# A change to a kernel

A Trainium2 kernel in Tile. Each change is traced through the code before it is run; then its result is given, and at the end why.

## The inputs

From the reference program:

~~~python
D_MODEL = 1024
BATCH = 1
SEQ = 256
DEPTH = 1
GRID_W = 64
DA_HEADS = 4
DA_HEAD_DIM = 64
DA_V_DIM = 2 * DA_HEAD_DIM
DA_WIDTH = DA_HEADS * DA_V_DIM
Q_BLOCK = 128
ROPE_THETA = 10000.0
NA_HEADS = 8
NA_HEAD_DIM = 64
NA_WIDTH = NA_HEADS * NA_HEAD_DIM
NA_KH_MAX = 8
NA_KW = 16
N_BRANCHES = 2
IN_COLS = 3 * DA_WIDTH + 3 * NA_WIDTH + N_BRANCHES * D_MODEL
IN_SPLITS = (DA_WIDTH, 2 * DA_WIDTH, 3 * DA_WIDTH,
             3 * DA_WIDTH + NA_WIDTH, 3 * DA_WIDTH + 2 * NA_WIDTH,
             3 * DA_WIDTH + 3 * NA_WIDTH)
N_EXPERTS = 32
TOP_K = 4
D_EXPERT = 1024
SWIGLU_ALPHA = 1.702
SWIGLU_LIMIT = 7.0
MOE_BLOCK = 256
LN_EPS = 1e-5
RMS_EPS = 1e-5
DEEPNORM_ALPHA = (2 * DEPTH) ** 0.25
DEEPNORM_BETA = (8 * DEPTH) ** -0.25
kernel_name = "hybrid_diffattn_natten_moe_deepnorm"
_drawn_inputs = setup_inputs
def setup_inputs(seed: int = 0) -> dict:
    key = jax.random.key(seed)
    ks = jax.random.split(key, 24)
    L = DEPTH
    f32 = jnp.float32
    def nrm(k, shape, s):
        return jax.random.normal(k, shape, f32) * s
    col_scale = jnp.concatenate([
        jnp.ones((2 * DA_WIDTH,), f32), jnp.full((DA_WIDTH,), DEEPNORM_BETA, f32),
        jnp.ones((2 * NA_WIDTH,), f32), jnp.full((NA_WIDTH,), DEEPNORM_BETA, f32),
        jnp.ones((N_BRANCHES * D_MODEL,), f32)])
    return {
        "x": nrm(ks[0], (BATCH, SEQ, D_MODEL), 1.0),
        "w_in": nrm(ks[1], (L, D_MODEL, IN_COLS), D_MODEL ** -0.5) * col_scale,
        "b_in": nrm(ks[2], (L, IN_COLS), 0.02),
        "lambda_q1": nrm(ks[3], (L, DA_HEAD_DIM), 0.1),
        "lambda_k1": nrm(ks[4], (L, DA_HEAD_DIM), 0.1),
        "lambda_q2": nrm(ks[5], (L, DA_HEAD_DIM), 0.1),
        "lambda_k2": nrm(ks[6], (L, DA_HEAD_DIM), 0.1),
        "subln_g": 1.0 + nrm(ks[7], (L, DA_V_DIM), 0.02),
        "rpb": nrm(ks[8], (L, NA_HEADS, 2 * NA_KH_MAX - 1, 2 * NA_KW - 1), 0.02),
        "w_branch_da": nrm(ks[9], (L, DA_WIDTH, D_MODEL), DA_WIDTH ** -0.5),
        "w_branch_na": nrm(ks[10], (L, NA_WIDTH, D_MODEL), NA_WIDTH ** -0.5),
        "w_out": nrm(ks[11], (L, D_MODEL, D_MODEL), D_MODEL ** -0.5) * DEEPNORM_BETA,
        "ln1_g": 1.0 + nrm(ks[12], (L, D_MODEL), 0.02),
        "ln1_b": nrm(ks[13], (L, D_MODEL), 0.02),
        "w_router": nrm(ks[14], (L, D_MODEL, N_EXPERTS), D_MODEL ** -0.5),
        "b_router": nrm(ks[15], (L, N_EXPERTS), 0.01),
        "w_mlp1": nrm(ks[16], (L, N_EXPERTS, D_MODEL, 2 * D_EXPERT), D_MODEL ** -0.5),
        "b_mlp1": nrm(ks[17], (L, N_EXPERTS, 2 * D_EXPERT), 0.02),
        "w_mlp2": nrm(ks[18], (L, N_EXPERTS, D_EXPERT, D_MODEL), D_EXPERT ** -0.5) * DEEPNORM_BETA,
        "b_mlp2": nrm(ks[19], (L, N_EXPERTS, D_MODEL), 0.02),
        "ln2_g": 1.0 + nrm(ks[20], (L, D_MODEL), 0.02),
        "ln2_b": nrm(ks[21], (L, D_MODEL), 0.02),
    }
def setup_inputs(seed=0):
    import zlib
    import numpy as np
    out = dict(_drawn_inputs(seed))
    spreads = {}
    factors = {'lambda_q1': 4.462,
     'lambda_k1': 3.372,
     'lambda_q2': 47.733,
     'subln_g': 4.156,
     'rpb': 48.772,
     'b_router': 3.014,
     'b_mlp1': 8.0,
     'b_mlp2': 6.504,
     'ln2_g': 8.718,
     'ln2_b': 8.107}
    for name, (base, spread) in spreads.items():
        noise = np.random.default_rng([zlib.crc32(name.encode()), seed]).standard_normal(out[name].shape)
        drawn = base * np.exp(spread * noise) if base else spread * noise
        out[name] = __import__('jax').numpy.asarray(drawn.astype(out[name].dtype))
    for name, factor in factors.items():
        out[name] = (out[name] * factor).astype(out[name].dtype)
    return out
~~~

## The kernel

This version passes the check below. Parts that the changes do not touch are left out, as marked.

~~~python
import math
from contextlib import ExitStack
import concourse.bass as bass
import concourse.tile as tile
from concourse import mybir
from concourse._compat import with_exitstack
from concourse.masks import make_identity
F32 = mybir.dt.float32
F32R = mybir.dt.float32r
I32 = mybir.dt.int32
AF = mybir.ActivationFunctionType
ALU = mybir.AluOpType
AX = mybir.AxisListType
T = 256
D = 1024
NE = 32
CAP = 64
RING = 5
SPL = 2
ALPHA = 2.0 ** 0.25
LN_EPS = 1e-5
LAM_INIT = 0.8 - 0.6 * math.exp(-0.3 * 0)
LIMIT = 7.0
SIG = 1.702
NEG = -1.0e30
@with_exitstack
def block_kernel(ctx: ExitStack, tc: tile.TileContext, x, xT, w_in, cols_in, b_v, lam_v,
                 rpbx, w_da, w_na, w_out, ln1_g, ln1_b, w_router, b_router,
                 w1, b1, w2, b2, ln2_g, ln2_b, consts, out):
    nc = tc.nc
    keep = ctx.enter_context(tc.tile_pool(name="keep", bufs=1))
    ringp = ctx.enter_context(tc.tile_pool(name="ring", bufs=RING))
    splp = ctx.enter_context(tc.tile_pool(name="spl", bufs=SPL))
    big = ctx.enter_context(tc.tile_pool(name="big", bufs=1))
    pp = ctx.enter_context(tc.tile_pool(name="pp", bufs=1, space=bass.MemoryType.PSUM))
    def act(o, i, f=AF.Copy, **kw):
        return nc.scalar.activation(o, i, f, **kw)
    def tt(o, a, b, op):
        return nc.vector.tensor_tensor(out=o, in0=a, in1=b, op=op)
    def bc(src, parts=128):
        n = src.shape[-1]
        return bass.AP(tensor=src.tensor, offset=src.offset, ap=[[0, parts], [1, n]])
    chunks = []
    for g in range(10):
        for s in range(2):
            chunks.append((w_in[s * 512:(s + 1) * 512, g * 512:(g + 1) * 512]
                           .rearrange("(k p) c -> p k c", p=128), 4))
    for half in range(2):
        for w in (w_da, w_na):
            chunks.append((w[:, half * 512:(half + 1) * 512].rearrange("(k p) c -> p k c", p=128), 4))
    for s in range(4):
        chunks.append((w_out[s * 256:(s + 1) * 256, :].rearrange("(k p) c -> p k c", p=128), 2))
    N1 = len(chunks)
    def m1c(e, u):
        return w1[e, u * 256:(u + 1) * 256, :].rearrange("(p r) c -> p r c", p=128)
    def m2c(e, u):
        return w2[e, u * 512:(u + 1) * 512, :].rearrange("(p k) c -> p k c", p=128)
    seq = []
    for e in range(NE + 1):
        if e < NE:
            seq += [("m1", e, c) for c in range(8)]
        if e:
            seq += [("m2", e - 1, c) for c in range(4)]
    queue = list(range((N1 + len(seq)) // 2))
    ring = {}
    home = {}
    def spl_tile():
        return splp.tile([128, 4096], F32, name="ring2", tag="sp")
    def ring_tile():
        return ringp.tile([128, 4096], F32, name="ring")
    def feed(where=ring_tile):
        if not queue:
            return
        u = queue.pop(0)
        t = where()
        home[u] = where
        for s in range(2):
            ring[2 * u + s] = t[:, s * 2048:(s + 1) * 2048]
        if 2 * u < N1:
            for i in (2 * u, 2 * u + 1):
                src, k = chunks[i]
                v = ring[i].rearrange("p (k c) -> p k c", k=k)
                if i == 0:
                    for j in range(4):
                        nc.sync.dma_start(v[:, j], src[:, j])
                        load_x(j)
                elif i < 3:
                    for j in range(2):
                        nc.sync.dma_start(v[:, 2 * j:2 * j + 2], src[:, 2 * j:2 * j + 2])
                else:
                    nc.sync.dma_start(v, src)
            return
        kind, e, c = expert_unit(u)
        if kind == "m1":
            nc.sync.dma_start(t.rearrange("p (r c) -> p r c", r=2), m1c(e, c // 2))
        else:
            v, src = t.rearrange("p (k c) -> p k c", k=4), m2c(e, c // 2)
            n = 2 if e == NE - 1 else 4
            for k in range(0, 4, n):
                nc.sync.dma_start(v[:, k:k + n], src[:, k:k + n])
    def expert_unit(u):
        return seq[2 * u - N1]
    half = [None]
    lnt = []
    def feed_half(s):
        if s == 0:
            half[0] = queue.pop(0) if queue else None
        u = half[0]
        if u is None:
            return
        home[u] = "half"
        kind, e, c = expert_unit(u)
        t = ring[2 * u + s] = big.tile([128, 2048], F32, name="ring5", tag=("nh", "xl")[s])
        if kind == "m1":
            nc.sync.dma_start(t, m1c(e, c // 2)[:, s])
        else:
            nc.sync.dma_start(t.rearrange("p (k c) -> p k c", k=2), m2c(e, c // 2)[:, 2 * s:2 * s + 2])
    def refill(i):
        where = home[i // 2]
        if where == "half":
            feed_half(i % 2)
        elif i % 2:
            if not queue and where is not ring_tile and not lnt:
                load_ln2(where())
            else:
                feed(where)
    parts = {}
    def split_tile():
        t = splp.tile([128, 2, 2, 1024], F32R, name="sp", tag="sp")
        return [[t[:, u, n] for n in range(2)] for u in range(2)]
    def split(i):
        if i < N1 and (i, 0) not in parts:
            t = split_tile()
            for u in range(2):
                s = ring[i][:, u * 1024:(u + 1) * 1024]
                ws = t[u]
                act(ws[0], s)
                tt(ws[1], s, ws[0].bitcast(F32), ALU.subtract)
                k = chunks[i][1] // 2
                parts[i, u] = [w.rearrange("p (k c) -> p k c", k=k) for w in ws]
    def wsplit(i):
        k = chunks[i][1] // 2
        p = [parts.pop((i, u)) for u in range(2)]
        return [lambda r, cols=slice(None), n=n: p[r // k][n][:, r % k, cols] for n in range(2)]
    ident = keep.tile([128, 128], F32, name="ident")
    lstrict = keep.tile([128, 128], F32, name="lstrict")
    ones = keep.tile([128, 128], F32, name="ones")
    eps = keep.tile([128, 1], F32, name="eps")
    warm = keep.tile([128, 1], F32, name="warm")
    maskM = keep.tile([128, 2, NE], F32, name="maskM")
    gates = keep.tile([128, 2, NE], F32, name="gates")
    posm = keep.tile([128, 2, NE], F32, name="posm")
    most = keep.tile([1, 1], I32, name="most")
    wr = keep.tile([128, 8, NE], F32, name="wr")
    br = keep.tile([1, 2, NE], F32, name="br")
    gbx = keep.tile([128, 2, 8], F32, name="gbx")
    make_identity(nc, ident)
    nc.vector.memset(ones, 1.0)
    nc.vector.memset(eps, LN_EPS)
    act(warm, eps, AF.Exp)
    nc.gpsimd.affine_select(out=lstrict, in_=ones, compare_op=ALU.is_gt, fill=0.0, base=0,
                            pattern=[[1, 128]], channel_multiplier=-1)
    def preload(f, after):
        act(warm[0:1], after, f, scale=0.0, bias=eps[0:1])
    after = {}
    def at(key, f, *a):
        after.setdefault(key, []).append((f, a))
    def run_after(key):
        for f, a in after.pop(key, ()):
            f(*a)
    p1_scope = ctx.enter_context(ExitStack())
    p1 = p1_scope.enter_context(tc.tile_pool(name="p1", bufs=1))
    xTt = big.tile([128, 8, T], F32, name="xTt", tag="an")
    col = keep.tile([128, 57], F32, name="col")
    binT, gcol, g1col, b1col = col[:, 0:40], col[:, 40:41], col[:, 41:49], col[:, 49:57]
    cst = p1.tile([128, 2 * T + 64], F32, name="cst")
    cs = cst[:, 0:2 * T].rearrange("p (a t) -> p a t", a=2)
    msk = cst[:, 2 * T:]
    lamt = p1.tile([128, 4, 64], F32, name="lamt")
    def load_x(q):
        nc.sync.dma_start(xTt[:, 2 * q:2 * q + 2],
                          xT[256 * q:256 * q + 256, :].rearrange("(k p) t -> p k t", p=128))
    p = pp.tile([128, 512], F32, name="tp", bufs=1)
    for j in range(10):
        nc.tensor.matmul(p[:, 0:128], lhsT=ones, rhs=ones, start=True, stop=True)
    bv = [p1.tile([128, 1, 512], F32, name="bv", tag="nb", bufs=3) for j in range(2)]
    for i in range(RING):
# ... lines 188 to 195 left out
    XH = big.tile([128, 8, T], F32R, name="XH", tag="xh")
    XL = big.tile([128, 8, T], F32R, name="XL", tag="xl")
# ... lines 198 to 207 left out
    nlam = p1.tile([128, 1], F32, name="nlam")
    lt = p1.tile([128, 2, 64], F32, name="lt")
    ls = p1.tile([128, 2], F32, name="ls")
    def neg_lam():
        tt(lt[:, 0], lamt[:, 0], lamt[:, 1], ALU.mult)
        tt(lt[:, 1], lamt[:, 2], lamt[:, 3], ALU.mult)
        nc.vector.tensor_reduce(out=ls, in_=lt, axis=AX.X, op=ALU.add)
        act(ls, ls, AF.Exp)
        tt(nlam, ls[:, 1:2], ls[:, 0:1], ALU.subtract)
        nc.vector.tensor_scalar(nlam, nlam, -LAM_INIT, None, op0=ALU.add)
        nc.vector.tensor_scalar(gcol, gcol, 1.0 - LAM_INIT, None, op0=ALU.mult)
    qq = big.tile([128, 2, 8, T], F32, name="qq", tag="qq")
    qk_da, qk_na = qq[:, 0], qq[:, 1]
    vv = big.tile([128, 2, 2, 512], F32, name="vv", tag="v")
    vt = [vv[:, j] for j in range(2)]
    pj = {}
    def proj_t(i):
        g, s = divmod(i, 2)
        wh, wl = wsplit(i)
        if s == 0:
            pj[g] = pp.tile([128, 4, T], F32, name="pj", bufs=2)
        for k in range(4):
            kk = s * 4 + k
            for c in range(4):
                cc = slice(c * 128, (c + 1) * 128)
                for j, (a, b) in enumerate(((wh, XH), (wl, XH), (wh, XL))):
                    nc.tensor.matmul(pj[g][:, c], lhsT=a(k, cc), rhs=b[:, kk],
                                     start=(kk == 0 and j == 0 and c % 2 == 0),
                                     stop=(kk == 7 and j == 2), skip_group_check=True)
    def proj_v(i):
        g, s = divmod(i, 2)
        wh, wl = wsplit(i)
        if s == 0:
            pj[g] = pp.tile([128, 2, 512], F32, name="pj", bufs=2)
        for k in range(4):
            kk = s * 4 + k
            for h in range(2):
                hh = slice(h * 128, (h + 1) * 128)
                for j, (a, b) in enumerate(((XH, wh), (XH, wl), (XL, wh))):
                    nc.tensor.matmul(pj[g][:, h], lhsT=a[:, kk, hh], rhs=b(k),
                                     start=(kk == 0 and j == 0), stop=(kk == 7 and j == 2),
                                     skip_group_check=True)
    def evac_t(g, dst, f=AF.Identity):
        for c in range(4):
            act(dst[:, c], pj[g][:, c], f, bias=binT[:, 4 * g + c:4 * g + c + 1])
    def rope(dst, g):
        cb = cs[:, 0:1].to_broadcast([128, 2, T])
        for u in range(2):
            qb = p1.tile([128, 2, T], F32, name="qb", tag="pr", bufs=2)
# ... lines 257 to 259 left out
            tm = p1.tile([128, 2, T], F32, name="tm", tag="w", bufs=2)
            for r in range(4):
                a, b = 32 * r, 32 * (r ^ 1)
                tt(tm[b:b + 32], qb[a:a + 32], cs[a:a + 32, 1:2].to_broadcast([32, 2, T]), ALU.mult)
            d = dst[:, 2 * u:2 * u + 2]
            tt(d, qb, cb, ALU.mult)
            tt(d, d, tm, ALU.add)
    def evac_v(g, j):
        tt(vt[j], pj[g], bv[j].to_broadcast([128, 2, 512]), ALU.add)
    SC, W, WT = {}, {}, {}
    aTsq = big.tile([128, 2, 4, T], F32, name="aTsq", tag="nh")
    aT, sq = aTsq[:, 0], aTsq[:, 1]
    PV = {}
    def da_scores(h):
        for c in range(2):
            SC[h, c] = pp.tile([128, 2, T], F32, name="sc", bufs=2)
        for q in range(2):
            for c in range(2):
                cc = slice(c * 64, (c + 1) * 64)
                nc.tensor.matmul(SC[h, c][:, q], lhsT=qk_da[cc, h, q * 128:(q + 1) * 128],
                                 rhs=qk_da[cc, 4 + h, :], start=True, stop=True)
    def da_softmax(h):
        pr = {}
        sms = {}
        for c in range(2):
            sc = SC.pop((h, c))
            sm = sms[c] = p1.tile([128, 4, 2], F32, name="sm", bufs=4)
            nc.vector.tensor_reduce(out=sm[:, 0], in_=sc, axis=AX.X, op=ALU.max)
            nc.vector.tensor_scalar(sm[:, 1], sm[:, 0], -0.125, None, op0=ALU.mult)
            pr[c] = p1.tile([128, 2, T], F32, name="pr", bufs=2)
# ... lines 290 to 293 left out
        W[h] = p1.tile([128, 2, T], F32, name="w", bufs=2)
# ... lines 295 to 299 left out
    def w_transpose(key):
        w = W.pop(key)
        tp = pp.tile([128, 2, T], F32, name="tp", bufs=1)
        for q in range(2):
            for k in range(2):
                nc.tensor.transpose(tp[:, k, q * 128:(q + 1) * 128], w[:, q, k * 128:(k + 1) * 128], ident)
        WT[key] = p1.tile([128, 2, T], F32, name="wt", bufs=2)
        act(WT[key], tp)
    def da_pv(h):
        wt = WT.pop(h)
        pv = pp.tile([128, T], F32, name="pv", bufs=1)
        for k in range(2):
            nc.tensor.matmul(pv, lhsT=vt[0][:, k, h * 128:(h + 1) * 128], rhs=wt[:, k],
                             start=(k == 0), stop=(k == 1))
        act(aT[:, h], pv)
        act(sq[:, h], aT[:, h], AF.Square)
    AA = big.tile([128, 2, 4, T], F32R, name="AA", tag="an")
    AH, AL = AA[:, 0], AA[:, 1]
    def da_norm(u):
        hh = slice(2 * u, 2 * u + 2)
        ms = pp.tile([128, 2, T], F32, name="tp", bufs=1)
        nc.tensor.matmul(ms, lhsT=ones, rhs=sq[:, hh], start=True, stop=True)
        rs = p1.tile([128, 2, T], F32, name="tm", tag="w", bufs=2)
        act(rs, ms, AF.Sqrt, scale=1.0 / 128.0, bias=eps)
        nc.vector.reciprocal(out=rs, in_=rs)
        nc.vector.scalar_tensor_tensor(out=rs, in0=aT[:, hh], scalar=gcol, in1=rs,
                                       op0=ALU.mult, op1=ALU.mult)
        act(AH[:, hh], rs)
        tt(AL[:, hh], rs, AH[:, hh].bitcast(F32), ALU.subtract)
    NB = {}
    def na_bias(h):
        NB[h] = p1.tile([128, 2, T], F32, name="nb", bufs=3)
        nc.sync.dma_start(NB[h], rpbx[h].rearrange("(q p) k -> p q k", p=128))
        v = NB[h].rearrange("p q (r c) -> p (q r) c", c=64)
        nc.gpsimd.tensor_tensor(out=v, in0=v, in1=msk[:, None, :].to_broadcast([128, 8, 64]), op=ALU.add)
    def na_scores(p):
        for s in range(2):
            SC["n", 2 * p + s] = pp.tile([128, 2, T], F32, name="sc", bufs=2)
        for q in range(2):
            for s in range(2):
                rr = slice(s * 64, s * 64 + 64)
                nc.tensor.matmul(SC["n", 2 * p + s][:, q], lhsT=qk_na[rr, p, q * 128:(q + 1) * 128],
                                 rhs=qk_na[rr, 4 + p, :], start=True, stop=True)
    def na_softmax(h):
        sc = SC.pop(("n", h))
        nb = NB.pop(h)
        s = p1.tile([128, 2, T], F32, name="pr", bufs=2)
        nc.vector.scalar_tensor_tensor(out=s, in0=sc, scalar=0.125, in1=nb, op0=ALU.mult, op1=ALU.add)
        sm = p1.tile([128, 4, 2], F32, name="sm", bufs=4)
        nc.vector.tensor_reduce(out=sm[:, 0], in_=s, axis=AX.X, op=ALU.max)
        nc.vector.tensor_scalar(sm[:, 1], sm[:, 0], -1.0, None, op0=ALU.mult)
        w = p1.tile([128, 2, T], F32, name="w", bufs=2)
# ... lines 352 to 357 left out
    NN = []
    def na_alloc():
        n = big.tile([128, 2, 4, T], F32R, name="NN", tag="nh")
        NN.extend((n[:, 0], n[:, 1]))
    def na_pv(p):
        wt = [WT.pop(("n", 2 * p + s)) for s in range(2)]
        pv = pp.tile([128, T], F32, name="pv", bufs=1)
        for k in range(2):
            for s in range(2):
                h = 2 * p + s
                nc.tensor.matmul(pv[s * 64:s * 64 + 64], lhsT=vt[1][:, k, h * 64:(h + 1) * 64], rhs=wt[s][:, k],
                                 start=(k == 0), stop=(k == 1), skip_group_check=True)
        act(NN[0][:, p], pv)
        tt(NN[1][:, p], pv, NN[0][:, p].bitcast(F32), ALU.subtract)
    G = {}
    YB = {}
    MT = {}
    def gate_alloc(n):
        G[n] = qq[:, "ab".index(n)]
    def gate(n, g, half, f):
        evac_t(g, G[n][:, 4 * half:4 * half + 4], f)
    def branch(i):
        half, n = divmod(i - 20, 2)
        wh, wl = wsplit(i)
        h_, l_ = ((AH, AL), NN)[n]
        y = pp.tile([128, 4, T], F32, name="pj", bufs=2)
        YB[half, n] = y
        for c in range(4):
            cc = slice(c * 128, (c + 1) * 128)
            for k in range(4):
                for j, (a, b) in enumerate(((wh, h_), (wl, h_), (wh, l_))):
                    nc.tensor.matmul(y[:, c], lhsT=a(k, cc), rhs=b[:, k],
                                     start=(k == 0 and j == 0 and c % 2 == 0),
                                     stop=(k == 3 and j == 2), skip_group_check=True)
    def gate_a(half):
        y = YB[half, 0]
        for u in range(2):
            g = slice(4 * half + 2 * u, 4 * half + 2 * u + 2)
            tt(G["a"][:, g], G["a"][:, g], y[:, 2 * u:2 * u + 2], ALU.mult)
    def merge(half):
        y = YB[half, 1]
        if half == 0:
            MT["h"] = big.tile([128, 8, T], F32R, name="MH", tag="xh")
            MT["l"] = big.tile([128, 8, T], F32R, name="ML", tag="xl")
        gb = G["b"]
        for u in range(2):
            g = slice(4 * half + 2 * u, 4 * half + 2 * u + 2)
            tt(gb[:, g], gb[:, g], y[:, 2 * u:2 * u + 2], ALU.mult)
            tt(gb[:, g], gb[:, g], G["a"][:, g], ALU.add)
            act(MT["h"][:, g], gb[:, g])
            tt(MT["l"][:, g], gb[:, g], MT["h"][:, g].bitcast(F32), ALU.subtract)
    OUT = {}
    def outproj(steps):
        ws = {s: wsplit(24 + s) for s in steps}
        if 0 in steps:
            for t in range(2):
                for h in range(2):
                    nm = ("sc", "sc", "tp", "pv")[2 * t + h]
                    OUT[t, h] = pp.tile([128, 512], F32, name=nm, bufs=2 if nm == "sc" else 1)
        for t in range(2):
            tk = slice(t * 128, (t + 1) * 128)
            for h in range(2):
                hs = slice(h * 512, (h + 1) * 512)
                for s in steps:
                    wh, wl = ws[s]
                    for k in range(2):
                        kk = 2 * s + k
                        for j, (a, b) in enumerate(((MT["h"], wh), (MT["h"], wl), (MT["l"], wh))):
                            nc.tensor.matmul(OUT[t, h], lhsT=a[:, kk, tk], rhs=b(k, hs),
                                             start=(kk == 0 and j == 0), stop=(kk == 7 and j == 2),
                                             skip_group_check=True)
    late = {}
    def late_loads():
        late["x"] = big.tile([128, 2, D], F32, name="xres", tag="an")
        nc.sync.dma_start(late["x"], x.rearrange("(q p) d -> p q d", p=128))
    def router_loads():
        nc.sync.dma_start(wr, w_router.rearrange("(k p) e -> p k e", p=128))
        nc.sync.dma_start(br[:, 0], b_router.rearrange("(o e) -> o e", o=1))
        for j, src in enumerate((ln1_g, ln1_b)):
            nc.gpsimd.dma_start(gbx[:, j].rearrange("p (c r) -> p c r", r=2), src.rearrange("(c p r) -> p c r", p=128, r=2))
    def router_fold():
        p = pp.tile([128, 512], F32, name="tp", bufs=1)
        for k in range(8):
            nc.tensor.matmul(p[0:1, 0:NE], lhsT=b1col[:, k:k + 1], rhs=wr[:, k], start=(k == 0), stop=(k == 7))
        tt(br[:, 1], br[:, 0], p[0:1, 0:NE], ALU.add)
        tt(wr, wr, g1col.rearrange("p (k o) -> p k o", o=1).to_broadcast([128, 8, NE]), ALU.mult)
    at(2, rope, qk_da[:, 0:4], 0)
    at(5, neg_lam)
# ... lines 446 to 457 left out
    at(12, na_alloc)
    for p, i in enumerate((12, 13, 15, 16)):
        for h in (2 * p, 2 * p + 1):
            at(i - 2, na_bias, h)
# ... lines 462 to 481 left out
    for i in range(N1):
        if i + 1 < N1:
            split(i + 1)
        if i < 20:
# ... lines 486 to 492 left out
        refill(i)
        if i == N1 - 1:
            feed_half(1)
            for j in range(SPL):
                feed(spl_tile)
        run_after(i)
        if i == 18:
            p1_scope.close()
            p2 = ctx.enter_context(tc.tile_pool(name="p2", bufs=1))
            p2b = ctx.enter_context(tc.tile_pool(name="p2b", bufs=1))
            last = ctx.enter_context(tc.tile_pool(name="last", bufs=1))
            feed(lambda: last.tile([128, 4096], F32, name="ring4"))
        if i == 23:
            feed_half(0)
            feed(lambda: big.tile([128, 4096], F32, name="ring3", tag="qq"))
    slot = p2.tile([128, CAP], F32, name="slot")
    slotp = p2.tile([128, 1], F32, name="slotp")
    stack = p2.tile([128, NE], F32R, name="stack")
    for j in range(2):
        nc.gpsimd.iota(slotp[j * CAP:(j + 1) * CAP], pattern=[[0, 1]], base=1, channel_multiplier=1,
                       allow_small_or_imprecise_dtypes=True)
    for j in range(3):
        nc.vector.tensor_copy(stack[j * NE:(j + 1) * NE], ident[:NE, :NE])
    nc.gpsimd.iota(slot, pattern=[[1, CAP]], base=1, channel_multiplier=0,
                   allow_small_or_imprecise_dtypes=True)
    order = ctx.enter_context(ExitStack())
    order.enter_context(tc.manual_schedule())
    xn = late["x"]
    st = [keep.tile([128, 2, 6], F32, name="bnst", bufs=2) for t in range(2)]
    mv = [keep.tile([128, 4], F32, name="bnmv", bufs=2) for t in range(2)]
    def cut(h):
        return slice(h * 512, (h + 1) * 512)
    def residual(t, h):
        v = xn[:, t, cut(h)]
        nc.vector.scalar_tensor_tensor(out=v, in0=v, scalar=ALPHA, in1=OUT[t, h], op0=ALU.mult, op1=ALU.add)
        nc.vector.bn_stats(out=st[t][:, h, :], in_=v)
    def normal(t):
        m = mv[t]
        nc.vector.bn_aggr(out=m[:, 0:2], in_=st[t])
        act(m[:, 2:3], m[:, 1:2], AF.Sqrt, bias=eps)
        nc.vector.reciprocal(out=m[:, 3:4], in_=m[:, 2:3])
        for h in range(2):
            v = xn[:, t, cut(h)]
            nc.vector.tensor_scalar(v, v, m[:, 0:1], m[:, 3:4], op0=ALU.subtract, op1=ALU.mult)
    x1T = big.tile([128, 8, T], F32, name="x1T", tag="xh")
    lgs = {}
    def turn(t):
        pt = [pp.tile([128, 4, 128], F32, name="sc", bufs=2) for u in range(2)]
        for u in range(2):
            for k in range(4):
                nc.tensor.transpose(pt[u][:, k], xn[:, t, (4 * u + k) * 128:(4 * u + k + 1) * 128], ident)
            act(x1T[:, 4 * u:4 * u + 4, t * 128:(t + 1) * 128], pt[u])
    def logits(t):
        pl = lgs[t] = pp.tile([128, 512], F32, name=("tp", "pv")[t], bufs=1)
        for k in range(8):
            nc.tensor.matmul(pl[:, 0:NE], lhsT=x1T[:, k, t * 128:(t + 1) * 128], rhs=wr[:, k], start=(k == 0), stop=False)
        nc.tensor.matmul(pl[:, 0:NE], lhsT=ones[0:1], rhs=br[:, 1], start=False, stop=True)
    m8s = {}
    def choose(t):
        pl = lgs[t][:, 0:NE]
        m8 = m8s[t] = keep.tile([128, 8], F32, name="m8", bufs=2)
        nc.vector.max(out=m8, in_=pl)
        lr = keep.tile([128, NE], F32, name="lr", bufs=2)
        top = keep.tile([128, 8], F32, name="top", bufs=2)
        nc.vector.memset(top[:, 4:8], -3.0e38)
        nc.vector.tensor_copy(top[:, 0:4], m8[:, 0:4])
        nc.vector.match_replace(out=lr, in_to_replace=top, in_values=pl, imm_value=-3.4e38)
        tt(maskM[:, t], lr, pl, ALU.not_equal)
    def keep_logits(t):
        lg = keep.tile([128, NE], F32, name="lg", bufs=2)
        nm = keep.tile([128, 2], F32, name="nm", bufs=2)
        nc.vector.tensor_copy(lg, lgs[t][:, 0:NE])
        nc.vector.tensor_scalar(nm[:, 0:1], m8s[t][:, 0:1], -1.0, None, op0=ALU.mult)
        lgs[t] = lg, nm
    PC = {}
    def count(t):
        PC[t] = pp.tile([128, 512], F32, name="sc", bufs=2)
        if t == 1:
            nc.tensor.matmul(PC[t][:, 0:NE], lhsT=ones, rhs=maskM[:, 0], start=True, stop=False)
        nc.tensor.matmul(PC[t][:, 0:NE], lhsT=lstrict, rhs=maskM[:, t], start=(t == 0), stop=True)
    def place(t):
        nc.vector.scalar_tensor_tensor(out=posm[:, t], in0=PC[t][:, 0:NE], scalar=1.0, in1=maskM[:, t],
                                       op0=ALU.add, op1=ALU.mult)
    def softmax_gates():
        for t in range(2):
            lg, nm = lgs[t]
            ex = keep.tile([128, NE], F32, name="ex", bufs=2)
# ... lines 580 to 582 left out
            nc.vector.reciprocal(out=nm[:, 1:2], in_=nm[:, 1:2])
            nc.vector.tensor_scalar(gates[:, t], ex, nm[:, 1:2], None, op0=ALU.mult)
            if t == 1:
                preload(AF.Sigmoid, ex[0:1, 0:1])
        pn = pp.tile([128, 512], F32, name="pv", bufs=1)
        for t in range(2):
            nc.tensor.matmul(pn[0:1, 0:NE], lhsT=ones[:, 0:1], rhs=maskM[:, t], start=(t == 0), stop=(t == 1))
        cmax = keep.tile([1, 1], F32, name="cmax")
        nc.vector.tensor_reduce(out=cmax, in_=pn[0:1, 0:NE], axis=AX.X, op=ALU.max)
        nc.vector.tensor_copy(most, cmax)
    P, XS, HP, HS, OP, AS, GT, GS = {}, {}, {}, {}, {}, {}, {}, {}
    xs = []
    def gather_alloc(g):
        if not xs:
            xs.append(big.tile([128, 2, 8, 2, CAP], F32, name="XS", tag="xh"))
        P[g] = p2.tile([128, 2, 2, CAP], F32, name="P", tag="P", bufs=1)
        XS[g] = xs[0][:, g % 2]
    def pick(g, ts=slice(0, 2)):
        v = posm[:, ts, 2 * g:2 * g + 2].rearrange("p t (e o) -> p t e o", o=1)
        n = slot.rearrange("p (o u c) -> p o u c", o=1, u=1)
        shape = [128, v.shape[1], 2, CAP]
        return tt(P[g][:, ts], n.to_broadcast(shape), v.to_broadcast(shape), ALU.is_equal)
    def gather(g, k0):
        px = pp.tile([128, 2, 2, CAP], F32, name="pv" if k0 % 4 else "tp", bufs=1)
        for u in range(2):
            k = k0 + u
            for t in range(2):
                v = xn[:, t].rearrange("q (c p r) -> q c r p", p=128, r=2)[:, k // 2, k % 2]
                nc.tensor.matmul(px[:, u], lhsT=v, rhs=P[g][:, t], start=(t == 0), stop=(t == 1))
        for u in range(2):
            k = k0 + u
            act(XS[g][:, k], px[:, u], AF.Identity, scale=gbx[:, 0, k:k + 1], bias=gbx[:, 1, k:k + 1])
    rows = p2.tile([128, 512], F32R, name="rows")
    def token_rows():
        z = p2b.tile([128, 2, 3, NE], F32, name="z", tag="gl", bufs=2)
        hi = z[:, :, 0].bitcast(F32R)
        nc.vector.tensor_copy(hi, gates)
        tt(z[:, :, 1], gates, z[:, :, 0], ALU.subtract)
        nc.vector.tensor_copy(z[:, :, 2], posm)
        nc.vector.memset(rows[0:64, 256:512].bitcast(F32), 0.0)
        nc.vector.memset(rows[64:96, 0:256].bitcast(F32), 0.0)
        return z
    def token_rows_turn(z):
        p = pp.tile([128, 2, 128], F32, name="pv", bufs=1)
        for t in range(2):
            nc.tensor.transpose(p[0:96, t], z[:, t].rearrange("p a e -> p (a e)"), ident)
        v = p.rearrange("p t n -> p (t n)")
        act(rows[0:64, 0:256], v[0:64])
        act(rows[64:96, 256:512], v[64:96])
    def onehot(e):
        p = pp.tile([128, 512], F32, name="pv", bufs=1)
        nc.tensor.matmul(p, lhsT=stack[0:96, e:e + 1].to_broadcast([96, 128]), rhs=rows[0:96], start=True, stop=True)
        GT[e] = p2b.tile([128, 256], F32R, name="GT", bufs=2)
        nc.vector.tensor_scalar(GT[e], p[:, 256:512], slotp[:, 0:1], None, op0=ALU.is_equal)
        GS[e] = keep.tile([128, 1], F32, name="GS", bufs=3)
        w = p2b.tile([128, 4 * CAP], F32, name="as", bufs=2)
        nc.vector.scalar_tensor_tensor(out=w, in0=GT[e].bitcast(F32), scalar=1.0, in1=p[:, 0:256], op0=ALU.mult,
                                       op1=ALU.mult, accum_out=GS[e])
    bT = []
    def bias_load():
        bT.append(big.tile([64, 1024], F32, name="b1r", tag="v"))
        nc.gpsimd.dma_start(bT[0], b1.rearrange("e (h n) -> (e h) n", h=2))
        bT.append(p2.tile([128, 2, 8, NE], F32, name="bT", bufs=1))
    def bias_turn(s):
        v = bT[0].rearrange("r (p j k s) -> r s k j p", j=2, k=2, s=2)
        p = pp.tile([128, 2, 2, NE, 2], F32, name="sc", bufs=2)
        for k in range(2):
            for j in range(2):
                nc.tensor.transpose(p[:, k, j].rearrange("p e h -> p (e h)"), v[:, s, k, j], ident[:64, :64])
        v = p.rearrange("p k j e h -> p (k j) e h")
        for h in range(2):
            act(bT[1][:, h, 4 * s:4 * s + 4], v[:, :, :, h])
    hsas = []
    def m1(i, e, c):
        if c == 0:
            for h in range(2):
                HP[h] = pp.tile([128, 512], F32, name="sc", bufs=2)
        w = ring[i].rearrange("q (h p j n) -> q h j p n", h=2, j=2, n=4)
        for h in range(2):
            for j in range(2):
                nc.tensor.matmul(HP[h][j * CAP:(j + 1) * CAP], lhsT=XS[e // 2][:, c, e % 2], rhs=w[:, h, j],
                                 start=(c == 0), stop=(c == 7), skip_group_check=True)
        refill(i)
        if c == 7:
            if not hsas:
                hsas.append(big.tile([128, 4, 512], F32, name="hsas", tag="v"))
# ... lines 669 to 671 left out
    def activate(e):
        AS[e] = hsas[0][:, 2 + e % 2].rearrange("p (a k c) -> p a k c", a=4, k=2)
        w = []
        for h in range(2):
            v = HS[e][:, h].rearrange("q (p k s) -> q s k p", k=2, s=2)
            nm = "sc" if e else ("tp", "pv")[h]
            p = pp.tile([128, 2, 2, 128], F32, name=nm, bufs=2 if e else 1)
            for s in range(2):
                for k in range(2):
                    nc.tensor.transpose(p[:, s, k], v[:, s, k], ident)
            gl = p2b.tile([128, 2, 4 * CAP], F32, name="gl", bufs=2)
            b = bT[1][:, h, :, e:e + 1].to_broadcast([128, 8, CAP])
            tt(gl.rearrange("p s (k c) -> p (s k) c", c=CAP), p.rearrange("p s k (j c) -> p (s k j) c", c=CAP), b,
               ALU.add)
            g, l = gl[:, 0], gl[:, 1]
            s = p2b.tile([128, 4 * CAP], F32, name="as", bufs=2)
            nc.vector.tensor_scalar(g, g, LIMIT, None, op0=ALU.min)
            act(s, g, AF.Sigmoid, scale=SIG)
            nc.vector.tensor_scalar(l, l, -LIMIT, LIMIT, op0=ALU.max, op1=ALU.min)
            w.append((g, l, s))
# ... lines 692 to 699 left out
    def m2(i, e, c):
        if c == 0:
            OP[e] = pp.tile([128, 512], F32, name="tp", bufs=1)
        for k in range(2):
            for j in range(2):
                n = k * 1024 + j * 512
                nc.tensor.matmul(OP[e][j * CAP:(j + 1) * CAP], lhsT=AS[e][:, c, k], rhs=ring[i][:, n:n + 512],
                                 start=(c + k == 0), stop=(c == 3 and k == 1), skip_group_check=True)
        refill(i)
        if c == 3:
            gate_o(e)
    OHL = {}
    def gate_o(e):
        oh = p2b.tile([128, 512], F32R, name="oh", bufs=1)
        ol = p2b.tile([128, 512], F32R, name="ol", bufs=1)
        act(oh, OP[e], scale=GS[e])
        nc.vector.scalar_tensor_tensor(out=ol, in0=OP[e], scalar=GS[e], in1=oh.bitcast(F32),
                                       op0=ALU.mult, op1=ALU.subtract)
        OHL[e] = oh, ol
    def combine(e):
        for n, w in enumerate(OHL[e]):
            for t in range(2):
                for j in range(2):
                    r = slice(j * CAP, (j + 1) * CAP)
                    nc.tensor.matmul(Y[t][:, j], lhsT=GT[e][r, t * 128:(t + 1) * 128], rhs=w[r], start=(e + n == 0),
                                     stop=False, skip_group_check=True)
    x1p = []
    def x1_load():
        gb = p2b.tile([4, 512], F32, name="gb", tag="oh", bufs=1)
        for j, src in enumerate((ln1_g, ln1_b)):
            nc.gpsimd.dma_start(gb[2 * j:2 * j + 2], src.rearrange("(h n) -> h n", h=2))
        x1p[:] = [gb, p2b.tile([128, 512], F32, name="x1p", tag="ol", bufs=1)]
    def x1_part(t, h, j):
        p = pp.tile([128, 512], F32, name="pv", bufs=1)
        gb, v = x1p
        nc.tensor.matmul(p, lhsT=ident[0:4, 2 * j + h:2 * j + h + 1].to_broadcast([4, 128]), rhs=gb, start=True, stop=True)
        tt(v, v if j else xn[:, t, cut(h)], p, ALU.add if j else ALU.mult)
    def y_x1(t, h):
        nc.tensor.matmul(Y[t][:, h], lhsT=lstrict, rhs=x1p[1], start=False, stop=False, skip_group_check=True)
    yb = []
    def y_bias_load():
        for h in range(2):
            yb.append(p2b.tile([64, 512], F32, name="b2t", tag="gl", bufs=2))
            for j in range(2):
                nc.gpsimd.dma_start(yb[h][j * NE:(j + 1) * NE], b2[:, cut(h)])
    def y_bias(h):
        bh = p2b.tile([64, 512], F32R, name="bh", tag="oh", bufs=1)
        bl = p2b.tile([64, 512], F32R, name="bl", tag="ol", bufs=1)
        act(bh, yb[h])
        tt(bl, yb[h], bh.bitcast(F32), ALU.subtract)
        for t in range(2):
            for w in bh, bl:
                nc.tensor.matmul(Y[t][:, h], lhsT=rows[0:64, t * 128:(t + 1) * 128], rhs=w, start=False, stop=False,
                                 skip_group_check=True)
    def load_ln2(t):
        t = t.rearrange("p (a d) -> p a d", a=4)
        lnt.extend((t[:, 0:2], t[:, 2:4]))
        for j, src in enumerate((ln2_g, ln2_b)):
            nc.gpsimd.dma_start(lnt[0][0:1, j], bc(src, 1))
    def spread_ln2(j, h):
        p = pp.tile([128, 512], F32, name="pv", bufs=1)
        nc.tensor.matmul(p, lhsT=ones[0:1], rhs=lnt[0][0:1, j, cut(h)], start=True, stop=True)
        act(lnt[0][:, j, cut(h)], p)
    def row_stats(h):
        for t in range(2):
            nc.vector.bn_stats(out=st[t][:, h, :], in_=Y[t][:, h])
    for e in range(NE):
        if e:
            at(("m1", e, 2), onehot, e)
            at(("m2", e - 1, 0), activate, e)
        at(("m1", e + 2, 1) if e + 2 < NE else ("m2", e + 1, 1) if e + 1 < NE else ("m2", e, 3), combine, e)
        g = e // 2 + 1
        if g < NE // 2:
            if e % 2 == 0:
                at(("m1", e, 4), gather_alloc, g)
                at(("m1", e, 4), pick, g)
            for k in ((0, 2), (4, 6))[e % 2] if e > 1 else ((0,), (2, 4, 6))[e]:
                at(("m1", e, 5 if e else 7), gather, g, k)
    late_z = []
    def gates_late():
        preload(AF.Exp, mv[1][0:1, 2:3])
        softmax_gates()
        late_z.append(token_rows())
    at(("m1", 0, 2), gates_late)
    at(("m1", 0, 4), lambda: token_rows_turn(late_z[0]))
    at(("m1", 1, 1), lambda: nc.gpsimd.tensor_scalar(lstrict, ident, ALPHA, None, op0=ALU.mult))
    for e in range(4):
        t, h = divmod(e, 2)
        at(("m1", e + 3, 1), x1_load)
        at(("m1", e + 3, 3), x1_part, t, h, 0)
        at(("m1", e + 3, 4), x1_part, t, h, 1)
        at(("m1", e + 3, 6), y_x1, t, h)
    at(("m1", 1, 3), onehot, 0)
    at(("m1", 1, 1), activate, 0)
    at(("m1", 8, 3), y_bias_load)
    at(("m1", 8, 4), y_bias, 0)
    at(("m1", 8, 6), y_bias, 1)
    for j in range(2):
        for h in range(2):
            at(("m2", NE - 2, 2 * j + h), spread_ln2, j, h)
    at(("m2", NE - 1, 3), row_stats, 0)
    Y = [pp.tile([128, 2, 512], F32, name="pj", bufs=2) for t in range(2)]
    bias_load()
    residual(0, 0)
    residual(0, 1)
    normal(0)
    residual(1, 0)
    residual(1, 1)
    turn(0)
    logits(0)
    normal(1)
    choose(0)
    turn(1)
# ... lines 813 to 825 left out
    bias_turn(1)
    m1(N1, *seq[0][1:])
    gather(0, 2)
    m1(N1 + 1, *seq[1][1:])
    gather(0, 4)
    m1(N1 + 2, *seq[2][1:])
    gather(0, 6)
    for j, (kind, e, c) in enumerate(seq):
        if j > 2:
            (m1 if kind == "m1" else m2)(N1 + j, e, c)
        run_after((kind, e, c))
    order.close()
    assert not after
    def rest(e, cols):
        for j in range(2):
            pos = p2b.tile([128, 128], F32, name="rpos", tag="as", bufs=2)
            nc.gpsimd.iota(pos, pattern=[[1, 128]], base=CAP + 1 + 128 * j, channel_multiplier=0,
                           allow_small_or_imprecise_dtypes=True)
            ohg = big.tile([128, 2, 2, 128], F32, name="rohg", tag="xh")
            oh, og = ohg[:, 0], ohg[:, 1]
            for t in range(2):
                nc.vector.tensor_scalar(oh[:, t], pos, cols[:, 0, t, 0:1], None, op0=ALU.is_equal)
                nc.vector.tensor_scalar(og[:, t], pos, cols[:, 0, t, 0:1], cols[:, 1, t, 0:1],
                                        op0=ALU.is_equal, op1=ALU.mult)
            gt = p2b.tile([128, 2, 128], F32, name="rgt", tag="GT", bufs=2)
            p = pp.tile([128, 2, 128], F32, name="pv", bufs=1)
            for t in range(2):
                nc.tensor.transpose(p[:, t], og[:, t], ident)
            act(gt, p)
            xga = big.tile([128, 2, 8, 128], F32, name="rxg", tag="v")
            xg = xga[:, 0]
            for u in range(2):
                p = pp.tile([128, 4, 128], F32, name="sc", bufs=2)
                for k in range(4):
                    kk = 4 * u + k
                    for t in range(2):
                        nc.tensor.matmul(p[:, k], lhsT=xn[:, t, kk * 128:(kk + 1) * 128], rhs=oh[:, t],
                                         start=(t == 0), stop=(t == 1))
                    act(xg[:, kk], p[:, k], AF.Identity, scale=g1col[:, kk:kk + 1], bias=b1col[:, kk:kk + 1])
            aT = xga[:, 1]
            def load(src, q):
                t = ringp.tile([128, 2, 4, 512], F32, name="rw", tag="ring")
                w = [t[:, u] for u in range(2)]
                for u in range(2):
                    nc.sync.dma_start(w[u], src[bass.ds(e, 1), u * 512:(u + 1) * 512, q * 512:(q + 1) * 512]
                                      .rearrange("o (k p) c -> p (o k) c", p=128))
                return w
            for q in range(4):
                w = load(w1, q)
                p = pp.tile([128, 512], F32, name="tp", bufs=1)
                for k in range(8):
                    nc.tensor.matmul(p, lhsT=xg[:, k], rhs=w[k // 4][:, k % 4], start=(k == 0), stop=(k == 7))
                hb = p2b.tile([128, 256, 2], F32, name="rh", tag="oh", bufs=1)
                src = b1[bass.ds(e, 1), q * 512:(q + 1) * 512]
                nc.sync.dma_start(hb.rearrange("p a b -> p (a b)"), src.to_broadcast([128, 512]))
                tt(hb, hb, p.rearrange("p (a b) -> p a b", b=2), ALU.add)
                g = p2b.tile([128, 2, 256], F32, name="rg", tag="ol", bufs=1)
                nc.vector.tensor_scalar(g[:, 0], hb[:, :, 0], LIMIT, None, op0=ALU.min)
                nc.vector.tensor_scalar(hb[:, :, 1], hb[:, :, 1], -LIMIT, LIMIT, op0=ALU.max, op1=ALU.min)
                act(g[:, 1], g[:, 0], AF.Sigmoid, scale=SIG)
                nc.vector.scalar_tensor_tensor(out=g[:, 0], in0=hb[:, :, 1], scalar=1.0, in1=g[:, 0],
                                               op0=ALU.add, op1=ALU.mult)
                tt(g[:, 0], g[:, 0], g[:, 1], ALU.mult)
                p = pp.tile([128, 2, 128], F32, name="pv", bufs=1)
                for u in range(2):
                    nc.tensor.transpose(p[:, u], g[:, 0, u * 128:(u + 1) * 128], ident)
                act(aT[:, 2 * q:2 * q + 2], p)
            for h in range(2):
                w = load(w2, h)
                p = pp.tile([128, 512], F32, name="tp", bufs=1)
                for k in range(8):
                    nc.tensor.matmul(p, lhsT=aT[:, k], rhs=w[k // 4][:, k % 4], start=(k == 0), stop=(k == 7))
                o = p2b.tile([128, 512], F32, name="ro", tag="oh", bufs=1)
                act(o, p)
                for t in range(2):
                    nc.tensor.matmul(Y[t][:, h], lhsT=gt[:, t], rhs=o, start=False, stop=False, skip_group_check=True)
    n_most = nc.values_load(most[0:1, 0:1], min_val=0, max_val=T)
    with tc.If(n_most > CAP):
        cn = p2.tile([128, 2, 2, 2, NE + 1], F32, name="rcols", tag="P", bufs=1)
# ... lines 905 to 921 left out
    nmr = keep.tile([128, 1], F32, name="nmr")
    nc.vector.scalar_tensor_tensor(out=nmr, in0=mv[1][:, 0:1], scalar=-1.0, in1=mv[1][:, 3:4],
                                   op0=ALU.mult, op1=ALU.mult)
    for t, h in ((1, 1), (0, 0), (0, 1), (1, 0)):
        v, y, m = fin[:, t, cut(h)], Y[t][:, h], mv[t]
        g, b = [lnt[:, j, cut(h)] for j in range(2)]
        if (t, h) == (1, 1):
            act(v, y, AF.Identity, scale=m[:, 3:4], bias=nmr)
            nc.gpsimd.tensor_tensor(out=v, in0=v, in1=g, op=ALU.mult)
            nc.gpsimd.tensor_tensor(out=v, in0=v, in1=b, op=ALU.add)
        else:
            nc.vector.scalar_tensor_tensor(out=v, in0=y, scalar=m[:, 0:1], in1=g, op0=ALU.subtract, op1=ALU.mult)
            nc.vector.scalar_tensor_tensor(out=v, in0=v, scalar=m[:, 3:4], in1=b, op0=ALU.mult, op1=ALU.add)
        (nc.sync, nc.scalar)[h].dma_start(out[t * 128:(t + 1) * 128, cut(h)], v)
def layouts(inp):
# ... lines 937 to 943 left out
    b = a["b_in"][0]
    r["cols_in"] = np.concatenate([b.reshape(40, 128), a["subln_g"], a["ln1_g"].reshape(8, 128),
                                  a["ln1_b"].reshape(8, 128)]).T
    r["b_v"] = np.stack([b[1024:1536], b[2560:3072]])
    r["lam_v"] = np.concatenate([a[k][0] for k in ("lambda_q1", "lambda_k1", "lambda_q2", "lambda_k2")])
    q = np.arange(T)
    row = q[None, :] // 64 - q[:, None] // 64 + 7
    col = np.clip(q[None, :] % 64 - q[:, None] % 64 + 15, 0, 30)
    r["rpbx"] = np.ascontiguousarray(a["rpb"][0][:, row, col])
    r["w_da"] = a["w_branch_da"][0]
    r["w_na"] = a["w_branch_na"][0]
    r["w_out"] = a["w_out"][0]
    r["ln1_g"], r["ln1_b"] = a["ln1_g"][0], a["ln1_b"][0]
    r["w_router"], r["b_router"] = a["w_router"][0], a["b_router"][0]
    r["w1"], r["b1"] = a["w_mlp1"][0], a["b_mlp1"][0]
# ... lines 959 to 970 left out
def kernel(**inputs):
# ... lines 972 to 976 left out
    for name, v in layouts(inputs).items():
        v = np.ascontiguousarray(v)
        arrays[f"in_{name}_dram"] = v
        args.append(nc.dram_tensor(f"in_{name}_dram", v.shape, mybir.dt.from_np(v.dtype),
                                   kind="ExternalInput").ap())
    o = nc.dram_tensor("out_0_dram", (T, D), F32, kind="ExternalOutput").ap()
# ... lines 983 to 987 left out
~~~

## The check

Each version is built for the chip and then run in the instruction-level simulator with its race detector on. The run must end, and the outputs must be finite and agree with the reference within bounds. A version can fail by a data race, a semaphore race, a deadlock, NaN or inf, wrong values, a read of memory that it has not written, or a refusal by the build. The simulator fills memory that was never written with NaN and refuses most reads of bytes that still belong to an earlier tile. Tile gives a tile its slot at its first write; tiles of one tag take their slots in the order in which the code first writes them, while other ready work may be reordered; a deadlock over slots is found when the kernel is built.

## Change 1, to the kernel above

~~~diff
--- before.py
+++ after.py
@@ -100,10 +100,11 @@
                 nc.sync.dma_start(v[:, k:k + n], src[:, k:k + n])
     def expert_unit(u):
         return seq[2 * u - N1]
-    half = [None]
+    half = [N1 // 2]
+    queue.remove(N1 // 2)
     lnt = []
     def feed_half(s):
-        if s == 0:
+        if s == 0 and N1 // 2 in home:
             half[0] = queue.pop(0) if queue else None
         u = half[0]
         if u is None:
@@ -544,9 +545,15 @@
             act(x1T[:, 4 * u:4 * u + 4, t * 128:(t + 1) * 128], pt[u])
     def logits(t):
         pl = lgs[t] = pp.tile([128, 512], F32, name=("tp", "pv")[t], bufs=1)
+        nc.tensor.matmul(pl[:, 0:NE], lhsT=ones[0:1], rhs=br[:, 1], start=True, stop=False)
+        if t == 0:
+            keep_clock(2)
         for k in range(8):
-            nc.tensor.matmul(pl[:, 0:NE], lhsT=x1T[:, k, t * 128:(t + 1) * 128], rhs=wr[:, k], start=(k == 0), stop=False)
-        nc.tensor.matmul(pl[:, 0:NE], lhsT=ones[0:1], rhs=br[:, 1], start=False, stop=True)
+            nc.tensor.matmul(pl[:, 0:NE], lhsT=x1T[:, k, t * 128:(t + 1) * 128], rhs=wr[:, k], start=False, stop=(k == 7))
+    def keep_clock(n):
+        p = pp.tile([128, 512], F32, name="sc", bufs=2)
+        for j in range(n):
+            nc.tensor.matmul(p[:, 0:128], lhsT=ones, rhs=ones, start=True, stop=True)
     m8s = {}
     def choose(t):
         pl = lgs[t][:, 0:NE]
@@ -724,18 +731,18 @@
                     nc.tensor.matmul(Y[t][:, j], lhsT=GT[e][r, t * 128:(t + 1) * 128], rhs=w[r], start=(e + n == 0),
                                      stop=False, skip_group_check=True)
     x1p = []
-    def x1_load():
-        gb = p2b.tile([4, 512], F32, name="gb", tag="oh", bufs=1)
-        for j, src in enumerate((ln1_g, ln1_b)):
-            nc.gpsimd.dma_start(gb[2 * j:2 * j + 2], src.rearrange("(h n) -> h n", h=2))
-        x1p[:] = [gb, p2b.tile([128, 512], F32, name="x1p", tag="ol", bufs=1)]
     def x1_part(t, h, j):
+        gb = p2b.tile([128, 4, 128], F32, name="gb", tag="oh", bufs=1)
+        for k in range(4):
+            act(gb[:, k], ident, scale=(g1col, b1col)[j][:, 4 * h + k:4 * h + k + 1])
         p = pp.tile([128, 512], F32, name="pv", bufs=1)
-        gb, v = x1p
-        nc.tensor.matmul(p, lhsT=ident[0:4, 2 * j + h:2 * j + h + 1].to_broadcast([4, 128]), rhs=gb, start=True, stop=True)
+        nc.tensor.matmul(p, lhsT=ones, rhs=gb.rearrange("p k c -> p (k c)"), start=True, stop=True)
+        if j == 0:
+            x1p[:] = [p2b.tile([128, 512], F32, name="x1p", tag="ol", bufs=1)]
+        v = x1p[0]
         tt(v, v if j else xn[:, t, cut(h)], p, ALU.add if j else ALU.mult)
     def y_x1(t, h):
-        nc.tensor.matmul(Y[t][:, h], lhsT=lstrict, rhs=x1p[1], start=False, stop=False, skip_group_check=True)
+        nc.tensor.matmul(Y[t][:, h], lhsT=lstrict, rhs=x1p[0], start=False, stop=False, skip_group_check=True)
     yb = []
     def y_bias_load():
         for h in range(2):
@@ -785,10 +792,9 @@
     at(("m1", 1, 1), lambda: nc.gpsimd.tensor_scalar(lstrict, ident, ALPHA, None, op0=ALU.mult))
     for e in range(4):
         t, h = divmod(e, 2)
-        at(("m1", e + 3, 1), x1_load)
-        at(("m1", e + 3, 3), x1_part, t, h, 0)
-        at(("m1", e + 3, 4), x1_part, t, h, 1)
-        at(("m1", e + 3, 6), y_x1, t, h)
+        at(("m1", 9 + e, 2), x1_part, t, h, 0)
+        at(("m1", 9 + e, 4), x1_part, t, h, 1)
+        at(("m1", 9 + e, 6), y_x1, t, h)
     at(("m1", 1, 3), onehot, 0)
     at(("m1", 1, 1), activate, 0)
     at(("m1", 8, 3), y_bias_load)
~~~

### Trace

1. The diff, hunk by hunk.
 - `half = [N1 // 2]`, `queue.remove(N1 // 2)` and the new condition in `feed_half`: which weight unit lands in tags `nh`/`xl`, and the `ring`/`home` indices.
 - `logits`: the bias matmul becomes the opener, the eight others follow; banks `tp`/`pv`.
 - `keep_clock`: one new PSUM tile of tag `sc`, two matmuls into it.
 - `x1_load` removed. `x1_part` builds `gb` [128,4,128] (tag `oh`) by four ScalarE copies and allocates `x1p` (tag `ol`) itself; `y_x1` reads `x1p[0]`.
 - Schedule: keys move from `e + 3` to `9 + e`, at chunks 2, 4, 6.

2. Unit numbering. The chunks number 20 + 4 + 4, so N1 = 28. `seq` holds 32·12 = 384 entries, so the queue is 0..205 and unit 14 is the first expert unit (`m1`, e=0, c=0,1). With five initial feeds (that loop's body is left out), units 0..4 are loaded, and the odd refills 1..17 pop 5..13. At i=18 `ring4` formerly popped 14 and now pops 15. The refills at 19, 21, 23 take 16, 17, 18. At i=23 `feed_half(0)` finds 14 not in `home`, keeps `half[0] = 14`, and sets `home[14]` and `ring[28]`. `ring3` then takes 19, the refills at 25 and 27 take 20 and 21, `feed_half(1)` sets `ring[29]`, and the two `sp` tiles take 22 and 23. Every unit is loaded exactly once.

3. Does the guard fire when a reload is due? `m1(28)` calls `refill(28)`; `home[14]` is `"half"`, so `feed_half(0)` runs with 14 now in `home` and pops 24. `refill(29)` loads the second half of 24. `refill(31)` pops 25 into `ring4`. In general unit u hands its storage to u+10, in consumption order within each tag. The `ring` tag holds 16, 17, 18, 20, 21: five tiles for five slots. No tile is wanted before an older one of its tag is consumed.

4. Can the earlier-needed second half block the start? Its DMA on the sync queue waits for the last reader of `ML` in tag `xl`, which is the out projection. That projection uses chunks 24..27, issued ahead on that queue, and nothing in it depends on unit 14. The first half waits in `nh` for the readers of `NN`, the last being `branch(23)`. The allocations of both halves stand at the same code positions as before, and none of the readers they wait for depends on unit 14, so no cycle arises here.

5. The tail. Unit 194 (offset 180, residue 0) is a half unit: it pops 204, and 195 pops 205. Unit 204 is `m2` e=31 c=0,1; the half load takes `m2c(...)[:, 2*s:2*s+2]`, the same k pair that `t[:, s*2048:...]` would hold, and `m2` reads it at `k*1024 + j*512`. Units 196..198 are ring and find the queue empty; 199 is `ring3`, where `load_ln2` runs once. Unit 204 then gives `half[0] = None` and both calls return. The line that sets `fin` is left out; tile tracking would order a shared slot after unit 204's readers.

6. `logits`. Opener: lhsT `ones[0:1]` [1,128], rhs `br[:, 1]` [1,32], output [128,32] with start=True. By the PSUM page of the Trainium skill such a write clears the bank's bits on the written quadrants and sets those of its columns, so the eight followers with start=False add. `br[:, 1]` comes from `router_fold`, before this phase. `OUT[1,0]` sits in `tp`, and `residual(1, 0)` has read it before `logits(0)`. The total is the same sum in another fp32 order, so only a near-exact router tie could change.

7. `keep_clock` inside the open group: does its start clear the partial sum? It writes an `sc` bank while `pl` is in `tp`; zero regions are per bank, so the sum survives. Slots: `turn(0)` takes sc A and B, `keep_clock` takes A once the ScalarE copy of `pt[0]` is done, and `turn(1)` takes B then A. That copy precedes `logits(0)` and waits only on transposes. The tile has no reader, hence is released after its two matmuls; nothing reads unwritten bytes. The function is defined before the first call of `logits`.

8. The new `gb`. `act(gb[:, k], ident, scale=...)` is a Copy with a [128,1] pointer scale, the operand form of `act(oh, OP[e], scale=GS[e])`. gb[p,k,c] = ident[p,c]·g[p,4h+k]. Contracting with `ones` gives p[m, k·128+c] = g1col[c, 4h+k]. By `layouts`, `a["ln1_g"].reshape(8, 128)` transposed makes that ln1_g[(4h+k)·128+c] = ln1_g[512h+128k+c], which is `cut(h)`. For h=1, k=3 the column is 7, the last one. `b1col` is identical in form. Output is 512 fp32, one bank; all of `gb` is written before the matmul.

9. `x1p`: at j=0 the tile is made and v = xn·gain is its full first write; at j=1 v + bias. `y_x1` multiplies by `lstrict`, overwritten at ("m1",1,1) with ALPHA times identity, long before e=9. `xn` stays live because gathers read it well past e=12, and no printed line rewrites it.

10. Tags `oh`/`ol`, one slot each. For trip e=0: `gate_o(7)` at ("m2",7,3), `combine(7)` at ("m1",9,1), then `x1_part` at (9,2) and (9,4), `y_x1` at (9,6), then `gate_o(8)` at ("m2",8,3). Last trip: `combine(10)` at (12,1), parts at (12,2), (12,4), `y_x1` at (12,6), `gate_o(11)` later. `y_bias` uses the tags at e=8, chunks 4 and 6, with no x1 trip open. The second `gb` waits only for the first one's matmul. Each former occupant has its last reader earlier in every queue.

11. Bank `pv` at chunk 2: `onehot(9)` is registered first, and its VectorE reads finish before the new matmul claims the slot. At chunk 4 the tile is read by `tt` before the gather at chunk 5 takes `pv`. `Y` banks were opened by `combine(0)` at ("m1",2,1), so additions at 9..12 accumulate, and `row_stats` comes at the end. The removed SWDGE loads leave no reader of the old four-row `gb`.

12. Weighing. No certain or possible fault was followed to a failure. The riskiest new access is the half unit 14 read by `m1(N1)` and `m1(N1+1)`, closed by `if s == 0 and N1 // 2 in home` with both `feed_half` calls before the expert loop. Next comes the single-slot `oh`/`ol` reuse, closed by `combine` at chunk 1. Residual risk lies in reordered router rounding and left-out lines. The forecast is a pass.

Verdict before the run: it passes the check (chance of passing: 90 in 100).

### Result

The version passed the check. It also gave the right result on a Trainium2 chip.

## Why change 1 passed

A near version deadlocked:

~~~text
DeadlockException: Deadlock detected!
Tile x1T_2043 (needed by I-2069, InstActivation from kernel.py::37) is waiting for a slot of tag 'xh' of pool 'big' (bufs=1); all of that tag's slots are held by MH_1755.
Tile sc_2077 (needed by I-2078, InstMatmult from kernel.py::556) is waiting for a slot of tag 'sc' (without tag= or offset=, a tile's tag is its name) of pool 'pp' (bufs=2); all of that tag's slots are held by sc_2063, sc_2064.
Tile ring5_2177 (needed by I-2178, InstDMACopy from kernel.py::116) is waiting for a slot of tag 'nh' of pool 'big' (bufs=1); all of that tag's slots are held by ring5_1899.
[cut]
~~~

From that version to this one:

~~~diff
--- before.py
+++ after.py
@@ -554,5 +554,5 @@
         p = pp.tile([128, 512], F32, name="sc", bufs=2)
         for j in range(n):
-            nc.tensor.matmul(p, lhsT=MT["h"][:, 0, 0:128], rhs=MT["h"][:, 0:2], start=True, stop=True)
+            nc.tensor.matmul(p[:, 0:128], lhsT=ones, rhs=ones, start=True, stop=True)
     m8s = {}
     def choose(t):
~~~

The easiest place to break was `keep_clock(2)`, called inside `logits(0)`, after `turn(0)`. `turn(0)` fills both `sc` slots with `pt`. Its `act(x1T[...], pt[u])` is the first write of `x1T`, so it also needs the single `xh` slot, which `MH` holds until its last reader is done.

The version that passed reads only `ones`, in `nc.tensor.matmul(p[:, 0:128], lhsT=ones, rhs=ones, ...)`. The last reader of `MT["h"]` is then `outproj`, ahead of `x1T`'s first write in code order. The copies run, an `sc` slot comes free and `keep_clock` proceeds.

The near version read `MT["h"]` there. I-2069 waited for `xh`, held by MH_1755. I-2078, in `keep_clock`, waited for `sc`, held by sc_2063 and sc_2064. Those are the two `pt` tiles, freed only by the blocked copies, while MH could be freed only after that matmul. That closes the cycle. The `nh` line, ring5_2177 behind ring5_1899, is likely a consequence.

The rule, from the stated slot behaviour and the message, is that a tile takes its slot at its first write, and the old holder keeps it until its last access, read or write, is done. The near version yielded no program for a chip.

The trace in hindsight. Step 7 decided it, by testing the `sc` rotation around `keep_clock`, but it left out the second slot in play. Its "waits only on transposes" is false: the first copy is also `x1T`'s first write and needs `xh`, so it waits for `MH`'s last reader too. That wait is harmless only because `keep_clock` reads `ones`. Step 12 ranks the half unit as riskiest and never names `xh`.

The recounts in steps 2, 3 and 5 hold: N1 = 28, 206 units, 14 handing over to 24, 194 to 204. Step 2 rests on the left-out initial feed loop, and step 5 on the left-out line that sets `fin`. The pass settles the router rounding for the tested inputs, along with the `oh`/`ol` reuse.

To carry over. When an added filler instruction reads an existing tile, check whether a later tile of the same single-slot tag has its first write before that read in code order, and whether the filler's own output slot waits on that write.
